# A change to a kernel

A Trainium2 kernel in raw Bass. Each change is traced through the code before it is run; then its result is given, and at the end why.

## The inputs

From the reference program:

~~~python
D_MODEL = 1024
BATCH = 1
SEQ = 512
DEPTH = 1
EPS = 1e-6
POOL_WINDOWS = (2, 4, 8, 16)
POOL_GROUPS = 4
POOL_WIDTH = D_MODEL // 2
POOL_GROUP_DIM = POOL_WIDTH // POOL_GROUPS
DN_HEADS = 8
DN_HEAD_DIM = 128
DN_WIDTH = DN_HEADS * DN_HEAD_DIM
CONV_WIDTH = 4
CHUNK = 64
PEER_HEADS = 8
N_KEYS = 128
N_EXPERTS = N_KEYS * N_KEYS
PEER_TOPK = 16
PEER_HALF = 128
PEER_QUERY_DIM = 2 * PEER_HALF
PEER_BLOCK = 64
SPLIT_POINTS = (
    POOL_WIDTH,
    POOL_WIDTH + 3 * DN_WIDTH,
    POOL_WIDTH + 4 * DN_WIDTH,
    POOL_WIDTH + 4 * DN_WIDTH + DN_HEADS,
    POOL_WIDTH + 4 * DN_WIDTH + 2 * DN_HEADS,
    POOL_WIDTH + 4 * DN_WIDTH + 2 * DN_HEADS + D_MODEL,
)
IN_COLS = POOL_WIDTH + 4 * DN_WIDTH + 2 * DN_HEADS + 2 * D_MODEL
HEAD_DIM = 64
NSA_HEADS = 8
NSA_KV_HEADS = 2
SWA_HEADS = 8
SWA_KV_HEADS = 2
CMP_BLOCK = 32
CMP_STRIDE = 16
CMP_HIDDEN = 256
SLC_BLOCK = 64
N_SELECT = 16
NSA_WINDOW = 512
SWA_WINDOW = 128
Q_BLOCK = 128
RMS_EPS = 1e-6
NEG = -1e30
def setup_inputs(seed=0):
    out = dict(first_inputs(seed))
    for name, value in second_inputs(seed + 1).items():
        if name != "x":
            out[name + "_2"] = value
    return out
def setup_inputs(seed=0):
    import zlib
    import numpy as np
    out = dict(_drawn_inputs(seed))
    spreads = {}
    factors = {'b_ada_2': 4.03, 'g_post_2': 2.67, 'pe_cmp_k_2': 64.0, 'pe_cmp_v_2': 8.0}
    for name, (base, spread) in spreads.items():
        noise = np.random.default_rng([zlib.crc32(name.encode()), seed]).standard_normal(out[name].shape)
        drawn = base * np.exp(spread * noise) if base else spread * noise
        out[name] = __import__('jax').numpy.asarray(drawn.astype(out[name].dtype))
    for name, factor in factors.items():
        out[name] = (out[name] * factor).astype(out[name].dtype)
    return out
~~~

## The kernel

This version passes the check below. Parts that the changes do not touch are left out, as marked.

~~~python
import numpy as np
import concourse.bass as bass
from concourse import mybir
from contextlib import ExitStack
D = 1024
S = 512
P = 128
KT = D // P
TT = S // P
HEADS = 8
HD = 128
TOPK = 16
RING = 8
EPS = 1e-6
# ... lines 15 to 20 stand in the diff
CONST = {}
_at = 0
for _n, _w in (("ident", P), ("ones", P), ("upper", P), ("iota", P), ("strict", P), ("block", LEVELS * P),
# ... lines 24 to 43 left out
N_STREAM = _at
class Steps:
    def __init__(self, sem, names):
# ... lines 47 to 57 stand in the diff
        def sem(name):
            return ctx.enter_context(nc.semaphore(name))
        consts = sb("consts", N_CONST)
        params = sb("params", N_PARAM)
        acts_at = -(-nc.sbuf_base // 32) * 32
        acts = sb("acts", 2 * KT * S)
# ... lines 64 to 67 left out
        work_at = -(-nc.sbuf_base // 32) * 32
        work = sb("work", 31600)
        ps = ctx.enter_context(nc.psum_tensor("ps", [P, 8, 512], f32))
# ... lines 71 to 76 left out
        ident, ones, upper, iota = (const(n) for n in ("ident", "ones", "upper", "iota"))
        def view(base, at, *dims):
            n = int(np.prod(dims))
            assert at + n <= base.shape[1], (at, dims)
            v = base[:, at:at + n]
            if len(dims) == 1:
                return v
            names = "abcd"[:len(dims)]
            return v.rearrange(f"p ({' '.join(names)}) -> p {' '.join(names)}", **dict(zip(names, dims)))
# ... lines 86 to 90 left out
        XT = view(acts, 0, KT, S)
        XN = view(acts, KT * S, KT, S)
# ... lines 93 to 132 left out
        TOP, POS, PF = r2.take(TT, 8, TOPK), r2.take(TT, 8, TOPK), r2.take(2, TT, 8, TOPK)
        SEL, EQ = r2.take(2, TT, 128), r2.take(2, 2048)
        GSUM = r2.take(TT, 8)
        TR = Region(work, 31600 - 1536)
        I1T, I2T, GTT = TR.take(S), TR.take(S), TR.take(S)
        r3 = Region(work)
        ONE_A, ONE_B = r3.take(16, P), r3.take(16, P)
        ADA_PART = (0, 32)
        ADA_ROWS = view(work, 0, 16 * P)
        GB = r3.take(2, EXPERTS_A, BLOCK_T)
        def split_at(name, base, at, *dims):
# ... lines 144 to 153 stand in the diff
        X_LO, RING_LO = split_at("xn_lo", acts_at, KT * S, KT, S), split_at("ring_lo", ring_at, 0, RING, 1024)
        X_HI1, W_HI1 = split_at("xn_hi_1", acts_at, 0, KT, S), split_at("w_hi_1", work_at, IN_HI, 2, 1024)
        BA_HI, BA_LO = split_at("ba_hi", work_at, IN_HI + 2048, KT * 16), split_at("ba_lo", work_at, IN_HI + 2176, KT * 16)
        r5 = Region(work)
        QA, ZZ, GT2, KD = r5.take(8, S), r5.take(8, S), r5.take(16, S), r5.take(3, 2, S)
        at2 = r5.at
        SQ1 = view(work, 0, KT, S)
        Z_HI, Z_LO = split_at("delta_hi", work_at, 0, KT, S), split_at("delta_lo", work_at, 24 * S, KT, S)
        M_HI1, W_HID = split_at("merged_hi_1", work_at, 8 * S, KT, S), split_at("w_hi_d", work_at, 16 * S, 2, 1024)
        O_HI, O_LO = split_at("attn_hi", work_at, 8 * S, 8, S), split_at("attn_lo", work_at, 0, 8, S)
        M_HI2 = split_at("merged_hi_2", work_at, at2, KT, S)
        W_HI3 = split_at("w_hi_3", work_at, at2 + 3 * TT * S, 2, 1024)
        KK, XC = r5.take(5, S), r5.take(2, 2, S)
        X_HI2, W_HI2 = split_at("xn_hi_2", work_at, r5.at, KT, S), split_at("w_hi_2", work_at, r5.at + KT * S, 2, 1024)
# ... lines 168 to 172 left out
        tile_done = sem("tile_done")
# ... lines 174 to 200 left out
        sc_done, sc_ready, topk_done, cand_ready = (sem(n) for n in (
            "sc_done", "sc_ready", "topk_done", "cand_ready"))
        cand_used, eq_ready, eq_mul, sel_ready = sem("cand_used"), sem("eq_ready"), sem("eq_mul"), sem("sel_ready")
        i1f_ready = sem("i1f_ready")
        gd_ready, ge_ready, gate_ready = sem("gd_ready"), sem("ge_ready"), sem("gate_ready")
        turned, turned_read = sem("turned"), sem("turned_read")
        onehot_a, onehot_b, gated_a = sem("onehot_a"), sem("onehot_b"), sem("gated_a")
        ada_rows, ada_turned = sem("ada_rows"), sem("ada_turned")
# ... lines 209 to 214 stand in the diff
        norm_part, xn_hi, xn_lo = sem("norm_part"), sem("xn_hi"), sem("xn_lo")
        tile_hi, tile_lo, ba_hi, ba_lo = sem("tile_hi"), sem("tile_lo"), sem("ba_hi"), sem("ba_lo")
        dup_done, xc_ready, cb_ready = sem("dup_done"), sem("xc_ready"), sem("cb_ready")
# ... lines 218 to 242 left out
        def nth(base, later):
            return base[0] if later is None else later * base[1] + base[0]
# ... lines 245 to 253 left out
        def _(sp):
            sp.wait_ge(x_part[3], 16)
            for s in range(RING):
                sp.dma_start(ring[:, s, :], stream[s, :, :]).then_inc(w_loaded[s], 16)
# ... lines 258 to 263 left out
            for n in range(RING * (loops + 1), N_STREAM):
                sp.wait_ge(tile_done, n - RING + 1)
                sp.dma_start(ring[:, n % RING, :], stream[n, :, :]).then_inc(w_loaded[n % RING], 16)
        @block.gpsimd
        def _(pool):
# ... lines 269 to 277 left out
            for g in range(4):
                pool.wait_ge(bank_free[g], 1)
                src = XA[:, g, :]
                for x in range(g + 1):
                    dst = pool_tmp[:, x % 2, :]
# ... lines 283 to 290 left out
            own = [0, 0]
            for r in range(HEADS // 2):
                def each(fn, steps=1):
                    for p in range(2):
                        if own[p]:
                            pool.wait_ge(dG[p].sem, own[p])
# ... lines 297 to 324 left out
            for d in range(KT):
                pool.wait_ge(bank_free[d % 4], (60 + d) // 4 + 1)
                g_.tensor_tensor(XN[:, d, :], GT[:, d, :], GT[:, 8 + d, :], ALU.add).then_inc(merged, 1)
            for h in range(8):
# ... lines 329 to 332 left out
                g_.tensor_tensor(CAND[:, :, 0:64].rearrange("p c (a b) -> p c a b", a=4),
                                 over(a[:, :, 0:4], 3, 16), over(b, 2, 4), ALU.add)
                g_.tensor_tensor(CAND[:, :, 64:112].rearrange("p c (a b) -> p c a b", a=12),
                                 over(a[:, :, 4:16], 3, 4), over(b[:, :, 0:4], 2, 12), ALU.add).then_inc(cand_ready, 1)
            pool.wait_ge(i1f_ready, 1)
            for x in range(8):
                c, z = divmod(x, 2)
                pool.wait_ge(eq_ready, x + 1)
# ... lines 341 to 347 stand in the diff
                    g_.tensor_tensor(rows, rows, over(GTT[:, ds(j * 16 + u, 4)], 2, P), ALU.mult)\
                        .then_inc(gated_a, 1)
            def load(g, par):
# ... lines 351 to 365 stand in the diff
                src = KK[g * 64:(g + 1) * 64, :, :]
                pool.dma_start(XC[0:64, :, g, :], src[:, 0:2, :]).then_inc(xc_ready, 16)
                pool.dma_start(XC[64:128, :, g, 0:S - 1], src[:, 0:2, 1:S]).then_inc(xc_ready, 16)
# ... lines 369 to 379 left out
            for d in range(KT):
                pool.wait_ge(bank_free[(137 + d) % 4], (137 + d) // 4 + 1)
                g_.tensor_tensor(XN[:, d, :], GT2[:, d, :], GT2[:, 8 + d, :], ALU.add).then_inc(merged, 1)
            pool.wait_ge(dup_done, 64)
        @block.scalar
        def _(act):
# ... lines 386 to 392 left out
            def tile_high(n0, t, dst, i=None):
# ... lines 394 to 397 left out
                nc.scalar.activation(dst[:, t % 2, :], ring[:, n % RING, :], ACT.Copy).then_inc(tile_hi, 1)
            def x_high(k, src, dst):
                nc.scalar.activation(dst[:, k, :], src[:, k, :], ACT.Copy).then_inc(xn_hi, 1)
            def square(k, src, dst):
                nc.scalar.activation(dst[:, k, :], src[:, k, :], ACT.Square).then_inc(norm_sq, 1)
# ... lines 403 to 405 left out
            for q in range(4):
                act.dma_start(view(acts, q * 2 * S, 2 * S), x_in[:, q * 2 * S:(q + 1) * 2 * S]).then_inc(x_part[q], 16)
            act.dma_start(params[:, :], params_in).then_inc(par_loaded, 16)
            act.dma_start(consts[:, :], consts_in).then_inc(par_loaded, 16)
# ... lines 410 to 415 left out
            nc.scalar.activation(BA_HI, param("w_ba"), ACT.Copy).then_inc(ba_hi, 1)
# ... lines 417 to 421 left out
            for m in range(4):
                act.wait_ge(tile_done, m + 1)
                tile_high(0, m + 2, W_HI1)
                take(m, XA[:, m, 16:], ACT.Copy).then_inc(bank_free[m % 4], 1)
            def raw_of(y, i=None):
# ... lines 427 to 430 left out
                take(4 + y, RAW[:, y % 2, 3:], ACT.Copy).then_inc(bank_free[y % 4], 1)
# ... lines 432 to 469 left out
            own = [0, 0]
# ... lines 471 to 474 left out
            for r in range(HEADS // 2):
                def each(fn, steps=1):
                    for p in range(2):
                        if own[p]:
                            act.wait_ge(dA[p].sem, own[p])
# ... lines 480 to 490 left out
                def ktok(p, h, s, b):
                    act.wait_ge(dT[p].sem, dT[p].done(r, "turn"))
                    nc.scalar.activation(four(s.kt), ps[:, b, :], ACT.Copy).then_inc(dA[p].sem, 1)
# ... lines 494 to 500 left out
                def lts(p, h, s, b):
                    act.wait_ge(dT[p].sem, dT[p].done(r, "lt"))
                    nc.scalar.activation(four(s.df), ps[:, b + 1, :], ACT.Copy).then_inc(dA[p].sem, 1)
# ... lines 504 to 509 left out
                for l in range(1, LEVELS):
                    def x(p, h, s, b):
                        act.wait_ge(dT[p].sem, dT[p].done(r, f"x{l}"))
                        nc.scalar.activation(four(s.x), ps[:, b, :], ACT.Copy).then_inc(dA[p].sem, 1)
                    each(x)
                for c in range(TT):
                    def vn(p, h, s, b):
                        act.wait_ge(dT[p].sem, dT[p].done(r, f"v{c}"))
                        nc.scalar.activation(s.vn, ps[:, b + 1, 0:P], ACT.Copy).then_inc(dA[p].sem, 1)
                    each(vn)
                def osq(p, h, s, b):
                    act.wait_ge(dV[p].sem, dV[p].done(r, f"o{TT - 1}"))
                    for c in range(TT):
                        last = nc.scalar.activation(s.x[:, c, :], s.t[:, c, :], ACT.Square,
                                                    accum_out=s.oss[:, c:c + 1])
# ... lines 525 to 530 left out
            act.dma_start(view(acts, 0, KT * S), x_in).then_inc(x_loaded, 16)
# ... lines 532 to 535 left out
            for t in range(DN_TILES):
# ... lines 537 to 542 left out
                else:
                    d = t - KT
                    act.wait_ge(bank_free[d % 4], (68 + d) // 4 + 1)
                    square(d, XT, SQ1)
            act.dma_start(keys.rearrange("p a b -> p (a b)"), keys_in).then_inc(keys_loaded, 16)
            root(1)
            for hz in range(17):
                if hz < 16:
                    act.wait_ge(tile_done, STREAM["query"] + hz + 1)
                    take(76 + hz, QP[:, hz, :], ACT.Copy).then_inc(bank_free[hz % 4], 1)
                if hz:
                    q = hz - 1
                    act.wait_ge(sc_done, q + 1)
                    if q >= 2:
# ... lines 557 to 562 stand in the diff
            nc.scalar.activation(zero_exp[:, 0:1], ea[:, 0:1], ACT.Copy).then_inc(gate_out, 4)
            nc.scalar.activation(zero_exp[:, 1:2], ea[:, 0:1], ACT.Copy).then_inc(gate_written[0], 16)
# ... lines 565 to 574 stand in the diff
                        for q in range(4):
                            act.wait_ge(token_mm, cc * (32 * 4) + j * 16 + (par * 64 + 4 * (q + 1) + 16))
                            nc.scalar.activation(
                                GB[:, par, :, ds(j * 16 + 4 * q, 4)],
                                ps[:, 4 + q, :].rearrange("p (t i) -> p i t", t=4), ACT.Copy)\
                                .then_inc(gate_out, 1)
                    act.wait_ge(gate_out, cc * 32 + (16 * (par + 1) + 4))
                    act.dma_start(gate_dram[ds(cc * 2 + par, 1), :, :, :].rearrange("o p i t -> p (o i t)"),
                                  GB[:, par, :, :].rearrange("p i t -> p (i t)")).then_inc(gate_written[par], 16)
            act.wait_ge(tile_done, STREAM["ada"] + 24)
            for p0, n in zip(ADA_PART, (16, 8)):
                last = nc.scalar.activation(ADA_ROWS[p0:p0 + 1, 0:n * P],
                                            ps[p0:p0 + 1, 0:n // 4, :].rearrange("p b n -> p (b n)"), ACT.Copy)
            last.then_inc(ada_rows, 1)
            act.wait_ge(x_lo, 1)
            e0 = STREAM["experts"]
            def high(n, dst, freed, i):
                act.wait_ge(w_loaded[n % RING], nth((16 * (n // RING + 1), 32), i))
                if freed is not None:
                    act.wait_ge(tile_done, nth((freed + 1, 16), i))
                nc.scalar.activation(dst, ring[:, n % RING, :], ACT.Copy).then_inc(split_hi, 1)
            def high_down(g, e, i=None):
                n = down_tile(g, e)
                freed = n - 2 if e >= 2 else (down_tile(g - 1, e + 2) if g else None)
                high(n, DH[:, e % 2, :], freed, i)
            def high_up(g, e, i=None):
                n = e0 + 8 * g + 8 + e if g < 31 else e0 + 252 + e
                high(n, UH[:, e, :], n - 8 if 0 < g < 31 else (n - 4 if g == 31 else None), i)
            def acts_of(g, e, i=None):
# ... lines 604 to 613 stand in the diff
                for e in range(GROUP):
                    high_up(g, e, i)
                    if e < 2:
                        high_down(g + 1, e + 2, i)
                    acts_of(g + 1, e, i)
                if g < 30:
                    for e in range(2):
                        high_down(g + 2, e, i)
            for e in range(2):
                high_down(0, e)
            for e in range(GROUP):
                if e < 2:
                    high_down(0, e + 2)
                acts_of(0, e)
            for e in range(2):
                high_down(1, e)
# ... lines 630 to 641 stand in the diff
            root(2)
            for k in range(KT):
                act.wait_ge(final_part, k + 1)
                square(k, XT, XN)
# ... lines 646 to 649 left out
            for k in range(KT):
                act.wait_ge(norm_part, KT + k + 1)
                x_high(k, XN, X_HI2)
# ... lines 653 to 663 left out
            for u in range(5):
                act.wait_ge(tile_done, n0 + 33 + u)
                tile_high(n0, 34 + u, W_HI2)
                take(124 + u, KK[:, u, :], ACT.Copy).then_inc(bank_free[u % 4], 1)
# ... lines 668 to 682 left out
            def exps(u):
                kind, h = UNITS[u]
                par = u % 3
# ... lines 686 to 688 left out
                for i in range(TT):
                    w, _ = key_cols(kind, i)
                    last = nc.scalar.activation(SS[:, par, i, 0:w], SS[:, par, i, 0:w], ACT.Exp,
                                                bias=nm[:, par, i:i + 1], scale=NSA_SCALE,
                                                accum_out=den[:, par, i:i + 1])
                last.then_inc(at_exp, 1)
            def copies(u):
                kind, h = UNITS[u]
                par = u % 2
# ... lines 698 to 722 left out
            for t in range(OUT_TILES):
# ... lines 724 to 730 left out
                if t >= 8:
                    take(145 + t - 8, ZZ[:, t - 8, :], ACT.Copy).then_inc(bank_free[(145 + t - 8) % 4], 1)
# ... lines 733 to 736 left out
            act.dma_start(out, view(acts, 0, KT * S)).then_inc(out_written, 16)
            act.wait_ge(out_written, 16)
        @block.vector
        def _(dve):
# ... lines 741 to 759 left out
            def tile_low(n0, t, hi, i=None):
                n = n0 + t
                dve.wait_ge(tile_hi, nth((SPLIT_BEFORE[n0] + t + 1, 8), i))
                v.tensor_tensor(RING_LO[:, n % RING, :], ring[:, n % RING, :], hi[:, t % 2, :].bitcast(f32),
                                ALU.subtract).then_inc(tile_lo, 1)
            def x_low(j, k, src, hi, lo):
                dve.wait_ge(xn_hi, 8 * j + k + 1)
                v.tensor_tensor(lo[:, k, :], src[:, k, :], hi[:, k, :].bitcast(f32), ALU.subtract).then_inc(xn_lo, 1)
# ... lines 768 to 771 left out
            v.memset(zero_w, 0.0).then_inc(acc_done, 8)
            dve.wait_ge(par_loaded, 32)
            dve.wait_ge(acc_done, 8)
# ... lines 775 to 780 left out
            v.tensor_tensor(BA_LO, param("w_ba"), BA_HI.bitcast(f32), ALU.subtract).then_inc(ba_lo, 1)
# ... lines 782 to 814 left out
            own = [0, 0]
# ... lines 816 to 818 left out
            for r in range(HEADS // 2):
                def each(fn, steps=1):
                    for p in range(2):
                        if own[p]:
                            dve.wait_ge(dV[p].sem, own[p])
# ... lines 824 to 857 left out
                def level0(p, h, s, b):
                    dve.wait_ge(dA[p].sem, dA[p].done(r, "lts"))
                    link(v.tensor_tensor(s.tt, s.df, over(const("block")[:, 0:P], 1, TT), ALU.mult))
                    v.tensor_tensor(s.tt, over(ident, 1, TT), s.tt, ALU.subtract).then_inc(dV[p].sem, 1)
# ... lines 862 to 881 left out
                for c in range(TT):
                    def r_(p, h, s, b):
                        dve.wait_ge(dT[p].sem, dT[p].done(r, f"pq{c}"))
                        v.scalar_tensor_tensor(s.r, ps[:, b, 0:P], nbeg[:, c, h:h + 1], s.vb[:, c, :],
                                               ALU.mult, ALU.add).then_inc(dV[p].sem, 1)
                    def so(p, h, s, b):
# ... lines 888 to 893 left out
                        if c < TT - 1:
                            dve.wait_ge(dV[p].sem, dV[p].done(r, f"s{c - 1}"))
                            v.scalar_tensor_tensor(s.state, s.state, s.egl[:, c:c + 1], ps[:, b + 1, 2 * P:3 * P],
                                                   ALU.mult, ALU.add).then_inc(dV[p].sem, 1)
                        link(v.tensor_scalar(s.t[:, c, :], ps[:, b, P:2 * P], egc[:, c, h:h + 1], None, ALU.mult))
                        v.tensor_tensor(s.t[:, c, :], s.t[:, c, :], o, ALU.add).then_inc(dV[p].sem, 1)
# ... lines 900 to 902 left out
                def dg(p, h, s, b):
                    dve.wait_ge(dA[p].sem, dA[p].done(r, "oroot"))
                    link(v.reciprocal(s.ors, s.ors))
                    v.tensor_tensor(s.lk, over(ident, 1, TT), over(s.ors, 2, P), ALU.mult).then_inc(dV[p].sem, 1)
# ... lines 907 to 923 left out
            for d in range(KT):
# ... lines 925 to 927 left out
                v.tensor_tensor(XT[:, d, :], XT[:, d, :], ps[:, d % 4, :], ALU.add).then_inc(bank_free[d % 4], 1)
            for b in range(4):
                dve.wait_ge(bank_free[b], 19)
            norm(1, XT, XN, param("ffn_norm_w")).then_inc(norm_done, 1)
# ... lines 932 to 951 left out
            for q in range(16):
                dve.wait_ge(sc_ready, q + 1)
# ... lines 954 to 981 left out
            for x in range(8):
# ... lines 983 to 986 left out
                v.tensor_reduce(SEL[:, z, c, :], EQ[:, x % 2, :].rearrange("p (n j) -> p n j", j=16),
                                AX.X, ALU.add).then_inc(sel_ready, 1)
            dve.wait_ge(ge_ready, 1)
# ... lines 990 to 997 stand in the diff
                        v.tensor_tensor(one[:, u:u + 4, :], over(iota, 1, 4), over(key[:, ds(j * 16 + u, 4)], 2, P),
                                        ALU.is_equal).then_inc(ready, 1)
            e0 = STREAM["experts"]
            def low(index, n, hi, lo, i):
                dve.wait_ge(split_hi, nth((index + 1, 16), i))
                v.tensor_tensor(lo, ring[:, n % RING, :], hi.bitcast(f32), ALU.subtract).then_inc(split_lo, 1)
            def low_down(g, e, i=None):
                n = down_tile(g, e)
                low(e if g == 0 else 8 * (g - 1) + SPLIT_D[e], n, DH[:, e % 2, :], DL[:, e % 2, :], i)
            def low_up(g, e, i=None):
                n = e0 + 8 * g + 8 + e if g < 31 else e0 + 252 + e
                low(8 * g + SPLIT_U[e] if g < 31 else 252 + e, n, UH[:, e, :], UL[:, e, :], i)
            def weigh(g, e, i=None):
                if e == 0:
                    dve.wait_ge(gate_loaded[g % 2], nth((16 * (g // 2 + 1), 16), i))
                dve.wait_ge(gelu_done, nth((4 * g + e + 1, 8), i))
                ge = GE[:, e % 2, :]
                v.tensor_tensor(ge.rearrange("p (c t) -> p c t", t=BLOCK_T), ge.rearrange("p (c t) -> p c t", t=BLOCK_T),
                                GG[:, g % 2, :, e, :], ALU.mult).then_inc(prod_done, 1)
# ... lines 1017 to 1023 stand in the diff
                        dve.wait_ge(y_done, nth((7 * g + d + 1, 14), i))
# ... lines 1025 to 1032 stand in the diff
                        low_down(g + 1, e + 2, i)
                    weigh(g + 1, e, i)
# ... lines 1035 to 1049 stand in the diff
            for bank, a, b in ((6, 0, 16), (7, 16, 24)):
# ... lines 1051 to 1063 stand in the diff
            link(norm(3, XT, XN, g_eff))
            for k in range(KT):
                v.tensor_scalar(XN[:, k, :], XN[:, k, :], mod[:, k:k + 1], None, ALU.add).then_inc(norm_part, 1)
# ... lines 1067 to 1069 left out
            for k in range(KT):
                x_low(X_IN2, k, XN, X_HI2, X_LO)
            with dve.Fori(0, 4) as i:
# ... lines 1073 to 1084 left out
            def scale(u):
                kind, h = UNITS[u]
                par = u % 3
# ... lines 1088 to 1106 left out
                if kind == "swa":
                    link(v.tensor_scalar(mx[:, par, :], mx[:, par, :], NSA_SCALE, param("sinks")[:, h:h + 1],
                                         ALU.mult, ALU.max))
                    v.tensor_scalar(nm[:, par, :], mx[:, par, :], -1.0, None, ALU.mult).then_inc(at_scaled, 1)
                else:
                    v.tensor_scalar(nm[:, par, :], mx[:, par, :], -NSA_SCALE, None, ALU.mult).then_inc(at_scaled, 1)
            def factors(u):
                kind, h = UNITS[u]
                par = u % 3
                dve.wait_ge(at_exp, u + 1)
                if kind == "swa":
                    link(v.tensor_tensor(den[:, par, :], den[:, par, :], esink[:, par, :], ALU.add))
                    v.reciprocal(fac[:, par, :], den[:, par, :]).then_inc(at_fac, 1)
# ... lines 1120 to 1124 left out
                v.tensor_tensor(fac[:, par, :], fac[:, par, :], gn[:, :, b], ALU.mult).then_inc(at_fac, 1)
# ... lines 1126 to 1169 left out
        def _(pe):
# ... lines 1171 to 1181 left out
            def three(o, wh, wl, xh, xl, first, last):
                mm(o, wh, xh, first, False)
                mm(o, wh, xl, False, False)
                return mm(o, wl, xh, False, last)
            def project_split(n0, t, m, j, wh, x, i=None):
                s = (n0 + t) % RING
                pe.wait_ge(tile_lo, nth((SPLIT_BEFORE[n0] + t + 1, 8), i))
                if m >= 4:
                    pe.wait_ge(bank_free[m % 4], m // 4 if i is None else i * 2 + m // 4)
                for k in range(KT):
                    if i is None:
                        pe.wait_ge(xn_lo, 8 * j + k + 1)
                    ks = slice(k * P, (k + 1) * P)
# ... lines 1195 to 1205 left out
            def project_half_split(n0, t, m, k0):
                s = (n0 + t) % RING
                pe.wait_ge(tile_lo, SPLIT_BEFORE[n0] + t + 1)
                for o in range(2):
                    pe.wait_ge(bank_free[(m + o) % 4], (m + o) // 4)
                    for k in range(4):
                        pe.wait_ge(xn_lo, 8 * X_ATTN + k0 + k + 1)
                        ks = slice(o * 512 + k * P, o * 512 + (k + 1) * P)
# ... lines 1214 to 1240 left out
            for c in range(TT):
                cs = slice(c * P, (c + 1) * P)
                for k in range(KT):
                    ks = slice(k * 16, (k + 1) * 16)
# ... lines 1245 to 1334 left out
            for hz in range(17):
                if hz < 16:
                    project(STREAM["query"] + hz, 76 + hz, XN)
                if hz:
                    q = hz - 1
                    pe.wait_ge(bank_free[(76 + q) % 4], (76 + q) // 4 + 1)
                    if q >= 4:
                        pe.wait_ge(sc_ready, q - 3)
# ... lines 1343 to 1355 stand in the diff
            def gate_tokens(j):
                for u in range(16):
                    if u % 4 == 0:
                        pe.wait_ge(gate_out, j * 4 + (u // 4 + 1))
                        pe.wait_ge(gated_a, j * 4 + (u // 4 + 1))
                        pe.wait_ge(onehot_b, j * 4 + (u // 4 + 1))
                    mm(ps[:, 4 + u // 4, (u % 4) * P:(u % 4 + 1) * P], ONE_B[:, u, :], ONE_A[:, u, :])\
                        .then_inc(token_mm, 1)
            for b in range(4):
                pe.wait_ge(bank_free[b], 23)
            for t in range(24):
                w = weights(STREAM["ada"] + t)
                p0 = ADA_PART[t // 16]
                for k in range(KT):
                    last = mm(ps[p0:p0 + 1, t // 4 % 4, (t % 4) * P:(t % 4 + 1) * P], param("c")[:, k:k + 1],
# ... lines 1371 to 1378 stand in the diff
                    if g or e >= 2:
# ... lines 1380 to 1386 stand in the diff
                pe.wait_ge(split_lo, nth((8 * g + SPLIT_U[3] + 1 if g < 31 else 256, 16), i))
                pe.wait_ge(w_done, nth((4 * g + 4, 8), i))
                for d in range(KT):
# ... lines 1390 to 1396 stand in the diff
                    if d < KT - 1:
                        last.then_inc(y_done, 1)
            hidden(0)
# ... lines 1400 to 1404 left out
            with pe.Fori(0, 15) as i:
                for g in range(2):
                    hidden(g + 1, i)
# ... lines 1408 to 1413 stand in the diff
            n0 = STREAM["w_in_2"]
            for t in range(5):
                project_split(n0, t, 92 + t, X_IN2, W_HI2, (X_HI2, X_LO))
            with pe.Fori(0, 4) as i:
# ... lines 1418 to 1482 left out
            def values(u):
                kind, h = UNITS[u]
                par, p0, t = u % 2, 64 * (h % 2), h // 2 + (4 if kind == "swa" else 0)
# ... lines 1486 to 1550 left out
def lay_out(inputs):
    a = {k: np.asarray(v) for k, v in inputs.items()}
    one = {k: v[0] for k, v in a.items()}
# ... lines 1554 to 1563 left out
    stream = np.concatenate([
# ... lines 1565 to 1573 left out
    params = {
# ... lines 1575 to 1580 left out
        "c": by_feature(one["c_2"]), "b_ada": by_feature(one["b_ada_2"]),
        "g_pre": by_feature(one["g_pre_2"]), "g_post": by_feature(one["g_post_2"]),
        "sinks": rows(one["sinks_2"]),
        "pe_k": one["pe_cmp_k_2"].reshape(16, P).T, "pe_v": one["pe_cmp_v_2"].reshape(16, P).T,
        "pool_w": one["pool_w"].transpose(1, 0, 2).reshape(P, 512),
        "w_ba": w[:, 4608:4624].reshape(KT, P, 16).transpose(1, 0, 2).reshape(P, 128),
        "w_cmp_k2": one["w_cmp_k2_2"].reshape(2, P, 64).transpose(1, 0, 2).reshape(P, 128),
        "w_cmp_v2": one["w_cmp_v2_2"].reshape(2, P, 64).transpose(1, 0, 2).reshape(P, 128),
    }
    both = np.stack([one["peer_keys_1"], one["peer_keys_2"]], axis=1)
    return {
        "x_in": one["x"].T.reshape(KT, P, S).transpose(1, 0, 2).reshape(P, KT * S),
        "stream": stream,
# ... lines 1594 to 1599 stand in the diff
    from concourse.bass_utils import run_bass_kernel_spmd
    nc = bacc.Bacc("TRN2", target_bir_lowering=False, num_devices=1)
    arrays = {k: np.ascontiguousarray(v) for k, v in lay_out(inputs).items()}
    aps = [nc.dram_tensor("dram_" + k, v.shape, mybir.dt.float32, kind="ExternalInput").ap() for k, v in arrays.items()]
    out = nc.dram_tensor("dram_out", [P, KT * S], mybir.dt.float32, kind="ExternalOutput").ap()
    program(nc, *aps, out)
    got = run_bass_kernel_spmd(nc, [{"dram_" + k: v for k, v in arrays.items()}], core_ids=[0]).results[0]["dram_out"]
    return got.reshape(P, KT, S).transpose(2, 1, 0).reshape(1, S, D)
~~~

## The check

Each version is built for the chip and then run in the instruction-level simulator with its race detector on. The run must end, and the outputs must be finite and agree with the reference within bounds. A version can fail by a data race, a semaphore race, a deadlock, NaN or inf, wrong values, a read of memory that it has not written, or a refusal by the build. The simulator fills memory that was never written with NaN and refuses most reads of bytes that still belong to an earlier tile.

## Change 1, to the kernel above

~~~diff
--- before.py
+++ after.py
@@ -15,6 +15,12 @@
 EXPERTS_A = 128
 GROUP = 4
 BLOCK_T = 64
+ND = 384
+CD = ND // BLOCK_T
+TD = ND // P
+LOOK = TD
+ROWS = 4
+PRE = 16
 NC_CMP = 31
 NSA_SCALE = 0.125
 LEVELS = 7
@@ -47,11 +53,11 @@
         self.sem, self.names = sem, names
     def done(self, rnd, name):
         return rnd * len(self.names) + self.names.index(name) + 1
-def program(nc, x_in, stream, params_in, consts_in, keys_in, out):
+def program(nc, x_in, stream, params_in, consts_in, keys_in, down_rows, up_rows, out):
     f32, u32 = mybir.dt.float32, mybir.dt.uint32
     ALU, ACT, AX = mybir.AluOpType, mybir.ActivationFunctionType, mybir.AxisListType
     ds = bass.ds
-    gate_dram = nc.dram_tensor("gate_matrix", [S // BLOCK_T, P, EXPERTS_A, BLOCK_T], f32).ap()
+    gate_dram = nc.dram_tensor("gate_matrix", [CD, P, EXPERTS_A, BLOCK_T], f32).ap()
     with ExitStack() as ctx:
         def sb(name, cols, dt=f32):
             return ctx.enter_context(nc.sbuf_tensor(name, [P, cols], dt))
@@ -144,10 +150,15 @@
             t = nc.alloc_sbuf_tensor_at(name, [P, int(np.prod(dims))], mybir.dt.float32r, offset=base + 4 * at)
             return view(t, 0, *dims)
         UH, UL = split_at("up_hi", work_at, 0, GROUP, 1024), split_at("up_lo", work_at, 4096, GROUP, 1024)
-        WH, WL = (split_at("act_hi", work_at, 8192, 2, GROUP, S), split_at("act_lo", work_at, 12288, 2, GROUP, S))
-        GG = view(work, 16384, 2, 8, GROUP, BLOCK_T)
-        XH, XL = split_at("x_hi", work_at, 20480, KT, S), split_at("x_lo", work_at, 24576, KT, S)
-        GE = view(work, 28672, 2, S)
+        WH, WL = (split_at("act_hi", work_at, 8192, 2, GROUP, ND), split_at("act_lo", work_at, 11264, 2, GROUP, ND))
+        GG = view(work, 14336, 2, CD, GROUP, BLOCK_T)
+        GE = view(work, 17408, 2, ND)
+        XH, XL = split_at("x_hi", work_at, 20480, KT, ND), split_at("x_lo", work_at, 23552, KT, ND)
+        XTOK, YTOK = view(work, 26624, 1024), view(work, 26624, 1024)
+        RIDX = view(work, 27648, P).bitcast(u32)
+        GATE_L, HID_L, W_L = view(work, 27776, P), view(work, 27904, P), view(work, 28032, P)
+        ROW_AT = (18176, 19200, 28160, 29184)
+        ROW = [view(work, at, 1024) for at in ROW_AT]
         DH, DL = split_at("down_hi", acts_at, KT * S, 2, 1024), split_at("down_lo", acts_at, KT * S + 2048, 2, 1024)
         assert SIDE == 48 * S
         assert max(r2.at, r3.at) <= 31600 - 1536
@@ -209,6 +220,11 @@
         token_mm, gate_out = sem("token_mm"), sem("gate_out")
         gate_written = [sem(f"gate_written_{p}") for p in range(2)]
         gate_loaded = [sem(f"gate_loaded_{p}") for p in range(2)]
+        row_loaded = [sem(f"row_loaded_{b}") for b in range(ROWS)]
+        row_used, ridx_ready = sem("row_used"), sem("ridx_ready")
+        x_turned, xtok_ready, gate_kept = sem("x_turned"), sem("xtok_ready"), sem("gate_kept")
+        hid_l_ready, gelu_l_done, w_l_ready = sem("hid_l_ready"), sem("gelu_l_done"), sem("w_l_ready")
+        ytok_ready, y_turned, y_added = sem("ytok_ready"), sem("y_turned"), sem("y_added")
         gelu_done, w_done, y_done, acc_done = sem("gelu_done"), sem("w_done"), sem("y_done"), sem("acc_done")
         x_hi, x_lo, split_hi, split_lo, prod_done = (sem(n) for n in ("x_hi", "x_lo", "split_hi", "split_lo", "prod_done"))
         w_hi = sem("w_hi")
@@ -341,7 +357,7 @@
                 e = EQ[:, x % 2, :].rearrange("p (h k j) -> p h k j", h=8, k=16)
                 idx = I1F[:, c, :, :].rearrange("p (h z) j -> p h z j", z=2)[:, :, z, :]
                 g_.tensor_tensor(e, e, over(idx, 2, 16), ALU.mult).then_inc(eq_mul, 1)
-            with pool.Fori(0, S // 16) as j:
+            with pool.Fori(0, ND // 16) as j:
                 for u in range(0, 16, 4):
                     pool.wait_ge(onehot_a, j * 4 + (u // 4 + 1))
                     rows = ONE_A[:, u:u + 4, :]
@@ -351,15 +367,28 @@
                 pool.dma_start(GG[:, par, :, :, :].rearrange("p c e t -> p c (e t)"),
                                gate_dram[:, :, ds(g * GROUP, GROUP), :].rearrange("c p e t -> p c (e t)"))\
                     .then_inc(gate_loaded[par], 16)
+            def look(n):
+                if n >= ROWS:
+                    pool.wait_ge(row_used, n - ROWS + 1)
+                table = down_rows if n < P else up_rows
+                pool.indirect_dma_start(ROW[n % ROWS], None, table,
+                                        bass.IndirectOffsetOnAxis(ap=RIDX[:, n % P:n % P + 1], axis=0))\
+                    .then_inc(row_loaded[n % ROWS], 16)
             for par in range(2):
-                pool.wait_ge(gate_written[par], 16 * (S // BLOCK_T // 2) + 16)
+                pool.wait_ge(gate_written[par], 16 * (CD // 2) + 16)
             load(0, 0)
+            pool.wait_ge(ridx_ready, 1)
+            for n in range(ROWS):
+                look(n)
             load(1, 1)
-            with pool.Fori(0, 15) as i:
-                pool.wait_ge(w_done, i * 8 + 4)
-                load(i * 2 + 2, 0)
-                pool.wait_ge(w_done, i * 8 + 8)
-                load(i * 2 + 3, 1)
+            for n in range(ROWS, PRE + ROWS):
+                look(n)
+            for g in range(30):
+                pool.wait_ge(w_done, 4 * g + 4)
+                load(g + 2, g % 2)
+                for n in range(PRE + ROWS + 8 * g, PRE + ROWS + 8 * g + 8):
+                    if n < 2 * P:
+                        look(n)
             for m in range(124, 129):
                 pool.wait_ge(bank_free[m % 4], m // 4 + 1)
             for g in range(2):
@@ -557,6 +586,9 @@
                         act.wait_ge(topk_done, q - 1)
                     nc.scalar.activation(SC[:, q % 2, :, :].rearrange("p c t -> p (c t)"), ps[:, 4 + q % 4, :],
                                          ACT.Copy).then_inc(sc_ready, 1)
+            for x in range(2):
+                act.wait_ge(x_turned, x + 1)
+                nc.scalar.activation(XTOK[:, x * 512:(x + 1) * 512], ps[:, 6 + x, :], ACT.Copy).then_inc(xtok_ready, 1)
             act.wait_ge(gd_ready, 1)
             nc.scalar.activation(TOP.rearrange("p c h k -> p (c h k)"), view(CAND_FLAT, 0, 512), ACT.Exp)\
                 .then_inc(ge_ready, 1)
@@ -565,10 +597,11 @@
             nc.scalar.activation(zero_exp[:, 2:3], ea[:, 0:1], ACT.Copy).then_inc(gate_written[1], 16)
             for n, dst in enumerate((I1T, I2T, GTT)):
                 act.wait_ge(turned, n + 1)
-                nc.scalar.activation(dst, ps[:, 4 + n, :], ACT.Copy).then_inc(turned_read, 1)
-            nc.scalar.activation(XH.rearrange("p k t -> p (k t)"), view(acts, KT * S, KT * S), ACT.Copy)\
+                nc.scalar.activation(dst[:, 0:ND], ps[:, 4 + n, 0:ND], ACT.Copy).then_inc(turned_read, 1)
+            act.wait_ge(gate_kept, 1)
+            nc.scalar.activation(XH, XN[:, :, 0:ND], ACT.Copy)\
                 .then_inc(x_hi, 1)
-            with act.Fori(0, S // BLOCK_T // 2) as cc:
+            with act.Fori(0, CD // 2) as cc:
                 for par in range(2):
                     act.wait_ge(gate_written[par], cc * 16 + 16)
                     with act.Fori(0, BLOCK_T // 16) as j:
@@ -604,10 +637,10 @@
                 act.wait_ge(tile_done, nth((down_tile(g, e) + 1, 16), i))
                 if g or e >= 2:
                     act.wait_ge(w_done, nth((4 * g + e - 1, 8), i))
-                nc.scalar.activation(GE[:, e % 2, :], ps[:, e % 2, :], ACT.Gelu).then_inc(gelu_done, 1)
+                nc.scalar.activation(GE[:, e % 2, :], ps[:, e % 2, 0:ND], ACT.Gelu).then_inc(gelu_done, 1)
                 if g == 0 and e == 0:
                     for par in range(2):
-                        act.wait_ge(gate_written[par], 16 * (S // BLOCK_T // 2) + 16)
+                        act.wait_ge(gate_written[par], 16 * (CD // 2) + 16)
                 act.wait_ge(prod_done, nth((4 * g + e + 1, 8), i))
                 nc.scalar.activation(WH[:, g % 2, e, :], GE[:, e % 2, :], ACT.Copy).then_inc(w_hi, 1)
             def step(g, i=None):
@@ -630,12 +663,18 @@
             act.wait_ge(ada_turned, 1)
             step(0)
             step(1)
-            with act.Fori(1, 15) as i:
+            with act.Fori(1, 7) as i:
+                for g in range(2, 4):
+                    step(g, i - 1)
+            act.wait_ge(hid_l_ready, 1)
+            nc.scalar.activation(W_L, HID_L, ACT.Gelu).then_inc(gelu_l_done, 1)
+            with act.Fori(7, 15) as i:
                 for g in range(2, 4):
                     step(g, i - 1)
             step(30)
             for e in range(GROUP):
                 high_up(31, e)
+            act.wait_ge(y_added, 1)
             for d in range(KT):
                 act.wait_ge(acc_done, 8 * 32 + d + 1)
                 square(d, XT, XN)
@@ -990,8 +1029,12 @@
             link(v.tensor_reduce(GSUM, TOP, AX.X, ALU.add))
             link(v.reciprocal(GSUM, GSUM))
             v.tensor_tensor(TOP, TOP, over(GSUM, 3, TOPK), ALU.mult).then_inc(gate_ready, 1)
+            v.scalar_tensor_tensor(RIDX, SEL[:, 0, LOOK, :], float(P), SEL[:, 1, LOOK, :], ALU.mult, ALU.add)\
+                .then_inc(ridx_ready, 1)
+            dve.wait_ge(gate_ready, 1)
+            v.tensor_copy(GATE_L, TOP[:, LOOK, :, :].rearrange("p h k -> p (h k)")).then_inc(gate_kept, 1)
             dve.wait_ge(turned_read, 3)
-            with dve.Fori(0, S // 16) as j:
+            with dve.Fori(0, ND // 16) as j:
                 for u in range(0, 16, 4):
                     dve.wait_ge(token_mm, j * 16 + (u + 4))
                     for one, key, ready in ((ONE_A, I1T, onehot_a), (ONE_B, I2T, onehot_b)):
@@ -1017,7 +1060,19 @@
                 dve.wait_ge(w_hi, nth((4 * g + e + 1, 8), i))
                 v.tensor_tensor(WL[:, g % 2, e, :], ge, WH[:, g % 2, e, :].bitcast(f32), ALU.subtract)\
                     .then_inc(w_done, 1)
-            def accumulate(g, i=None):
+            def down_row(n, i=None):
+                col = n if i is None else i * 16 + n
+                dve.wait_ge(row_loaded[n % ROWS], nth((16 * (n // ROWS + 1), 64), i))
+                v.scalar_tensor_tensor(ROW[n % ROWS], ROW[n % ROWS], 1.0, XTOK, ALU.mult, ALU.mult,
+                                       accum_out=HID_L[:, ds(col, 1)]).then_inc(row_used, 1)
+            def up_row(n, i=None):
+                col = n if i is None else i * 16 + n
+                m = n + P
+                dve.wait_ge(row_loaded[n % ROWS], nth((16 * (m // ROWS + 1), 64), i))
+                dve.wait_ge(row_used, nth((m, 16), i))
+                v.scalar_tensor_tensor(YTOK, ROW[n % ROWS], W_L[:, ds(col, 1)], YTOK, ALU.mult, ALU.add)\
+                    .then_inc(row_used, 1)
+            def accumulate(g, i=None, row=None, at=0):
                 n = e0 + 8 * g + 8 if g < 31 else e0 + 252
                 for d in range(KT):
                     if d < KT - 1:
@@ -1025,8 +1080,10 @@
                     else:
                         dve.wait_ge(tile_done, nth((n + 4, 16), i))
                     dve.wait_ge(acc_done, nth((8 * g + d + 1, 16), i))
-                    v.tensor_tensor(XT[:, d, :], XT[:, d, :], ps[:, 2 + d % 4, :], ALU.add).then_inc(acc_done, 1)
-            def step(g, i=None):
+                    v.tensor_tensor(XT[:, d, 0:ND], XT[:, d, 0:ND], ps[:, 2 + d % 4, 0:ND], ALU.add).then_inc(acc_done, 1)
+                    if row:
+                        row(at + d, i)
+            def step(g, i=None, row=None, at=0):
                 for e in range(GROUP):
                     low_up(g, e, i)
                     if e < 2:
@@ -1035,15 +1092,18 @@
                 if g < 30:
                     for e in range(2):
                         low_down(g + 2, e, i)
-                accumulate(g, i)
+                accumulate(g, i, row, at)
             dve.wait_ge(x_hi, 1)
-            v.tensor_tensor(XL, XN, XH.bitcast(f32), ALU.subtract).then_inc(x_lo, 1)
+            v.tensor_tensor(XL, XN[:, :, 0:ND], XH.bitcast(f32), ALU.subtract).then_inc(x_lo, 1)
             for e in range(2):
                 low_down(0, e)
+            dve.wait_ge(xtok_ready, 2)
             for e in range(GROUP):
                 if e < 2:
                     low_down(0, e + 2)
                 weigh(0, e)
+                for n in range(PRE // GROUP):
+                    down_row(e * (PRE // GROUP) + n)
             for e in range(2):
                 low_down(1, e)
             dve.wait_ge(ada_turned, 1)
@@ -1051,13 +1111,27 @@
                 last = v.tensor_tensor(mod[:, a:b], ps[:, bank, a:b], param("b_ada")[:, a:b], ALU.add)
             link(last)
             link(v.scalar_tensor_tensor(g_eff, mod[:, 8:16], 1.0, param("g_pre"), ALU.add, ALU.mult))
-            with dve.Fori(0, 15) as i:
+            with dve.Fori(0, 7) as i:
                 for g in range(2):
-                    step(g, i)
+                    step(g, i, down_row, PRE + 8 * g)
+            dve.wait_ge(row_used, P)
+            v.memset(YTOK, 0.0).then_inc(hid_l_ready, 1)
+            dve.wait_ge(gelu_l_done, 1)
+            v.tensor_tensor(W_L, W_L, GATE_L, ALU.mult).then_inc(w_l_ready, 1)
+            dve.wait_ge(w_l_ready, 1)
+            with dve.Fori(7, 15) as i:
+                for g in range(2):
+                    step(g, i, up_row, 8 * g - 7 * 16)
             step(30)
             for e in range(GROUP):
                 low_up(31, e)
+            for x in range(2):
+                dve.wait_ge(y_turned, x + 1)
+                own = XT[:, 4 * x:4 * x + 4, ND:S]
+                last = v.tensor_tensor(own, own, ps[:, x, :].rearrange("p (k t) -> p k t", k=4), ALU.add)
+            last.then_inc(y_added, 1)
             accumulate(31)
+            dve.wait_ge(y_added, 1)
             dve.wait_ge(acc_done, 8 * 32 + 8)
             norm(2, XT, XT, param("final_norm_w"), final_part)
             dve.wait_ge(final_part, KT)
@@ -1343,13 +1417,19 @@
                     for c in range(TT):
                         last = mm(ps[:, 4 + q % 4, c * P:(c + 1) * P], QP[:, q, c * P:(c + 1) * P], keys[:, q, :])
                     last.then_inc(sc_done, 1)
+            for x in range(2):
+                pe.wait_ge(sc_ready, 16)
+                for k in range(4):
+                    last = nc.tensor.transpose(ps[:, 6 + x, k * P:(k + 1) * P], XN[:, 4 * x + k, ND:S], ident)
+                last.then_inc(x_turned, 1)
             for z, bank in ((0, 4), (1, 5)):
-                for c in range(TT):
+                for c in range(TD):
                     pe.wait_ge(sel_ready, 8)
                     last = nc.tensor.transpose(ps[:, bank, c * P:(c + 1) * P], SEL[:, z, c, :], ident)
                 last.then_inc(turned, 1)
             pe.wait_ge(gate_ready, 1)
-            for c in range(TT):
+            pe.wait_ge(xtok_ready, 2)
+            for c in range(TD):
                 last = nc.tensor.transpose(ps[:, 6, c * P:(c + 1) * P], TOP[:, c, :, :].rearrange("p h k -> p (h k)"), ident)
             last.then_inc(turned, 1)
             pe.wait_ge(turned_read, 3)
@@ -1371,8 +1451,6 @@
                               w[:, k * P:(k + 1) * P], k == 0, k == KT - 1)
                 last.then_inc(tile_done, 1)
                 gate_tokens(t)
-            with pe.Fori(24, S // 16) as j:
-                gate_tokens(j)
             def hidden(g, i=None):
                 for e in range(GROUP):
                     pe.wait_ge(split_lo, nth((8 * (g - 1) + SPLIT_D[e] + 1 if g else e + 1, 16), i))
@@ -1380,7 +1458,7 @@
                         pe.wait_ge(gelu_done, nth((4 * g + e - 1, 8), i))
                     for k in range(KT):
                         ks = slice(k * P, (k + 1) * P)
-                        last = three(ps[:, e % 2, :], DH[:, e % 2, ks], DL[:, e % 2, ks], XH[:, k, :], XL[:, k, :],
+                        last = three(ps[:, e % 2, 0:ND], DH[:, e % 2, ks], DL[:, e % 2, ks], XH[:, k, :], XL[:, k, :],
                                      k == 0, k == KT - 1)
                     last.then_inc(tile_done, 1)
             def expert_out(g, i=None):
@@ -1390,7 +1468,7 @@
                     pe.wait_ge(acc_done, nth((8 * g + d + 5, 16), i))
                     dd = slice(d * P, (d + 1) * P)
                     for e in range(GROUP):
-                        last = three(ps[:, 2 + d % 4, :], UH[:, e, dd], UL[:, e, dd], WH[:, g % 2, e, :],
+                        last = three(ps[:, 2 + d % 4, 0:ND], UH[:, e, dd], UL[:, e, dd], WH[:, g % 2, e, :],
                                      WL[:, g % 2, e, :], e == 0, e == GROUP - 1)
                         if d == KT - 1:
                             last.then_inc(tile_done, 1)
@@ -1408,6 +1486,12 @@
                     expert_out(g, i)
             hidden(31)
             expert_out(30)
+            pe.wait_ge(gelu_done, 128)
+            pe.wait_ge(row_used, 2 * P)
+            for x in range(2):
+                for k in range(4):
+                    last = nc.tensor.transpose(ps[:, x, k * P:(k + 1) * P], YTOK[:, (4 * x + k) * P:(4 * x + k + 1) * P], ident)
+                last.then_inc(y_turned, 1)
             expert_out(31)
             for j in (2, 3):
                 sum_squares(j, XN)
@@ -1594,6 +1678,7 @@
         "params": np.concatenate([params[k] for k in PARAM], axis=1),
         "consts": shape_constants(),
         "keys": both.transpose(3, 0, 1, 2).reshape(P, 2048),
+        "down_rows": one["peer_down"], "up_rows": one["peer_up"],
     }
 def kernel(**inputs):
     import concourse.bacc as bacc
~~~

### Trace

1. The diff in order.
   - Constants: `ND = 384`, `CD = 6`, `TD = 3`, `LOOK = 3`, `ROWS = 4`, `PRE = 16`. `program` gains `down_rows` and `up_rows`, and `gate_dram` has 6 blocks.
   - `work` layout in words: WH 8192–11264, WL 11264–14336, GG 14336–17408, GE 17408–18176, XH 20480–23552, XL 23552–26624, XTOK/YTOK 26624–27648, RIDX 27648, GATE_L, HID_L and W_L up to 28160. The four ROW buffers start at 18176, 19200, 28160 and 29184.
   - Semaphores `row_loaded[4]`, `row_used`, `ridx_ready`, `x_turned`, `xtok_ready` and others are added.
   - Pool: the gated loop runs 24 trips, and `look` does row gathers.
   - ACT: XTOK copies from banks 6 and 7, 384-column turns, XH after `gate_kept`, 3 trips of `cc`, Gelu into the moved GE, and a Gelu on HID_L.
   - DVE: RIDX, GATE_L, `down_row`, `up_row`, narrowed `accumulate`, and the final addition.
   - PE: transposes into banks 6 and 7, narrowed matmuls, no trailing gate loop, and a final transpose of YTOK into banks 0 and 1.

2. Do the gate counts still meet? PE calls `gate_tokens(t)` for t in 0..23, which is ND//16 = 24. ACT's last wait is `cc*128 + j*16 + (par*64 + 4*(q+1) + 16)` with cc=2, j=3, par=1, q=3: 256+48+64+16+16 = 400. That is 384 tokens plus the offset of 16, whose initial increment is in lines left out. Each `gate_written` gets 16 at first and three stores of 16, total 64, and `16 * (CD // 2) + 16` is 64. The removed `pe.Fori(24, S // 16)` leaves no unmet wait.

3. PSUM banks for the new transposes. PE waits `sc_ready, 16` before writing banks 6 and 7, so ACT has copied every score. ACT copies them to XTOK and increments `xtok_ready`. PE waits `xtok_ready, 2` before the TOP transpose into bank 6, and bank 7 is next written in `gate_tokens`, later on PE. That closes it.

4. RIDX and GATE_L. RIDX reads `SEL[:, 0..1, 3, :]`, reduced earlier on DVE. The two `link(...)` calls around GSUM follow those reduces on the same queue. TOP is followed by `dve.wait_ge(gate_ready, 1)` before GATE_L reads it. Largest index is 127*128+127 = 16383, below 2^24, so the fp32 arithmetic is exact. The r2 extents that would say whether XTOK and RIDX miss live r2 data are in lines left out.

5. Who held the new GE bytes before? `r3 = Region(work)` takes ONE_A (16*128 = 2048), ONE_B (2048) and GB (2*128*64 = 16384). With a start of 0, as `ADA_ROWS = view(work, 0, 16 * P)` and the XH boundary at 20480 suggest, GB occupies 4096–20480, with par 0 at 4096–12288 and par 1 at 12288–20480. GE[0] is 17408–17792 and GE[1] 17792–18176, both inside GB par 1. The old GE at 28672–29696 lay outside GB.

6. Which accesses touch GB par 1 last? At cc=2, par=1, ACT issues `act.dma_start(gate_dram[...], GB[:, par, :, :]...).then_inc(gate_written[par], 16)`. This DMA reads 12288–20480 and its completion brings `gate_written[1]` to 64. ACT only issues it; the Trainium skill's DMA page says the full completion increment is what shows that a transfer is over, so queue position on ACT does not order later ACT writes after the read.

7. Does ACT wait for 64 before writing GE? After the loop it waits `tile_done` for the ada tiles, copies ADA_ROWS, waits `x_lo`, runs `high_down(0, 0..1)`, then `high_down(0, 2)` and `acts_of(0, 0)`. That function reads: `act.wait_ge(tile_done, ...)`; no `w_done` wait for g=0, e=0; `nc.scalar.activation(GE[:, e % 2, :], ps[:, e % 2, 0:ND], ACT.Gelu)`; and only then `for par in range(2): act.wait_ge(gate_written[par], 16 * (CD // 2) + 16)`. The wait stands after the GE write. It guards WH at 8192, not GE.

8. Could an order come through another engine? `high` waits on `w_loaded` (SP stream DMAs, released by `tile_done`) and `tile_done`. `x_lo` comes from DVE after `x_hi`. The tile_done of hidden(0), e=0, comes from PE after `split_lo, 1`, which comes from DVE's `low_down(0, 0)` after `split_hi`. None includes a `gate_written[1]` of 64. Pool does wait for 64, but its signals, `gate_loaded` and `row_loaded`, are first awaited by DVE in `weigh(0, 0)` and `down_row`. `weigh(0, 0)` itself waits for `gelu_done, 1`, so it comes after the Gelu. ACT's printed waits in the cc loop at cc=2 ask only for `cc * 16 + 16` = 48, the previous store. So the read of GB by the last par 1 store and the write of GE[0] have no order between them.

9. Does the overlap really hold address by address? Word 17408 is offset 5120 in GB par 1, which is i = 80, t = 0. The store reads the whole `GB[:, par, :, :]` of all 128 partitions, so all of GE[0] is among the bytes read. The suspicion stands: a write-after-read hazard on SBUF.

10. The other buffers in old GB space. ROW[0] at 18176 and ROW[1] at 19200 are filled by Pool only after both 64 waits. GG at 14336 likewise. WH is written after ACT's wait, WL after `w_hi`. XH and XL start at 20480, clear of GB. ROW[3] runs 29184–30208 over I1T at 30064–30576, but I1T's last one-hot reads precede the token matmuls and so the 64 waits. These close.

11. Row streaming. The prologue uses 16 down rows and steps 0–13 use 8 each: 16+112 = 128. In the second loop at i=7, g=0, d=0: n = -112, col = 0, m = 16, `row_loaded` 16*5+64*7 = 528 = 16*33 (row 128 in slot 0), and `row_used` 16+112 = 128. The last step ends at 256. Pool at iteration g asks up to `row_used` 24+8g, reached by the accumulation of step g, whose group loads were already issued. No cycle shows. `memset(YTOK)` follows `row_used, P`, so the last XTOK read is over.

12. Tail. PE waits `gelu_done, 128` before writing banks 0 and 1, and `row_used, 2 * P` before reading YTOK. DVE adds into columns ND..S and ACT waits `y_added`. Counts agree.

13. Weighing. The fault of steps 5–9 holds on the printed waits alone and needs no rare schedule for a detector that looks for ordering: the first Gelu write into GE against the outstanding store of GB par 1. The values may well come out right, because hidden(0) follows much work. The forecast is a data race in SBUF. The remaining doubt is the Region start and the r2 extents, which are not printed.

Verdict before the run: it fails with a data race (chance of passing: 10 in 100).

### Result

The version failed with a data race.

~~~text
RaceCondition: Single-core race (core 0)
WRITE(work) without proper synchronization with prior op READ(work) that updates gate_written_1 to 64, but this WRITE only waited on gate_written_1 >= 48. The prior op is SDMA packets on HWDGE queue of Activation (qActDynamicHW) engines 0,1,2,3,4,5,6,7,8,9,10,11,12,13,14,15 (#13 on engine 0).
Prior Instruction I-3075 : ACT DMACopy out=[dt.float32@gate_matrix_set:R[Activation_tmp_3073][[8192, 128], [1, 8192]], R64[Activation_bcreg1_lo:Activation_bcreg1_hi]] in=[dt.float32@work_set+12288:[[31600, 128], [1, 8192]], R64[Activation_bcreg1_lo:Activation_bcreg1_hi]] queue=qActDynamicHW mode=Copy oob_is_err=True cce_op=AluOpType.bypass single_packet=False ant_dge_precooked=True  update:S[gate_written_1]+=16
Current Instruction I-3090 : ACT Activation wait:S[tile_done]>=113 out=[dt.float32@work_set+17408:[[31600, 128], [1, 384]]] in=[dt.float32@ps_set:[[4096, 128], [1, 384]], 0, 1, 0] func=ActivationFunctionType.Gelu  update:S[gelu_done]++1
~~~

## Trying a fix

Steps 5 to 9 found this fault. I-3075 is the last par 1 store, which brings gate_written_1 to 64; I-3090 is the Gelu writing GE[0] at 17408, ordered only after 48. The existing waits for 64 must precede that Gelu.

~~~diff
--- before.py
+++ after.py
@@ -638,8 +638,8 @@
                 if g or e >= 2:
                     act.wait_ge(w_done, nth((4 * g + e - 1, 8), i))
-                nc.scalar.activation(GE[:, e % 2, :], ps[:, e % 2, 0:ND], ACT.Gelu).then_inc(gelu_done, 1)
                 if g == 0 and e == 0:
                     for par in range(2):
                         act.wait_ge(gate_written[par], 16 * (CD // 2) + 16)
+                nc.scalar.activation(GE[:, e % 2, :], ps[:, e % 2, 0:ND], ACT.Gelu).then_inc(gelu_done, 1)
                 act.wait_ge(prod_done, nth((4 * g + e + 1, 8), i))
                 nc.scalar.activation(WH[:, g % 2, e, :], GE[:, e % 2, :], ACT.Copy).then_inc(w_hi, 1)
~~~

Both stores out of GB are complete before the first Gelu writes GE, and GE[1], WH and everything later on ACT follow the same waits. The stores depend on nothing after the Gelu, so the moved waits can be met, and no count changes. The residual risk is a second fault that the first hid: the row gathers, the DVE accumulator columns or the final transposes of YTOK, none of which the failing run necessarily reached. Chance of passing: 80 in 100.

The patched version passed the check.

The run confirms that waiting for both semaphores at 64 before the first Gelu cures the race, and no second fault showed; the patched version was not run on a chip. It keeps the change's layout and adds no wait, only an earlier place for two. What it gives up is the overlap of that first Gelu with the last stores out of GB. Moving GE out of GB, to bytes whose earlier accesses are ordered before the Gelu, would also remove this race.

## Why change 1 failed

The deciding rule is the Trainium skill's DMA page: only the full completion increment shows that a transfer is over. Before the change, the place of GE outside GB protected the first Gelu, so a wait that stood after it and before WH sufficed. A chip can therefore store Gelu values in place of gates; how often was not measured.

The trace in hindsight. The forecast was right. Steps 5 to 9 decided it, and they hold: the old and new place of GE, the 48 against 64, and the wait after the Gelu. Recounted: 64, 48, 400, offset 5120 giving i = 80, and 528 = 16·33 hold. In step 11, 24+8g holds for g up to 28; at g = 29 the guard `if n < 2 * P` stops at n = 255, so the highest wait there is for 252, and the absence of a cycle is not touched.

Step 5 inferred that `Region(work)` starts at 0; the message's `work_set+12288` agrees with that for GB. Step 4 left the r2 extents open; the passing run of the patched version reports no fault there for XTOK and RIDX, which keep their places. Step 13's remark that values "may well come out right" was a guess, not run. The trace named no second fault.

To carry over. When a change moves a buffer inside a shared work area, find which earlier buffers held the new bytes and check that every earlier access to them is ordered before the first write there, on the writing engine or through a chain of waits. For a DMA, start that order from its full completion increment. A wait placed for the old layout may stand too late for the new one.
